# A change to a kernel

A Trainium2 kernel in raw Bass. Each change is traced through the code before it is run; then its result is given, and at the end why.

## The inputs

From the reference program:

~~~python
D_MODEL = 1024
BATCH = 1
SEQ = 512
DEPTH = 2
CHUNK = 64
SC_WIDTH = D_MODEL // 2
SC_KERNEL = 3
GLA_HEADS = 4
GLA_DK = D_MODEL // 2 // GLA_HEADS
GLA_DV = D_MODEL // GLA_HEADS
GLA_RANK = 16
GLA_GATE_NORM = 16.0
CF_KERNEL = 31
MLP_HIDDEN = 4 * D_MODEL
EPS = 1e-6
GLA_KEY = GLA_HEADS * GLA_DK
GLA_VAL = GLA_HEADS * GLA_DV
AB_SPLIT = (SC_WIDTH, SC_WIDTH, SC_WIDTH, GLA_KEY, GLA_KEY, GLA_VAL, GLA_VAL, GLA_RANK)
AB_IN = sum(AB_SPLIT)
AB_MIX = SC_WIDTH + GLA_VAL
kernel_name = "hybrid_shortconv_gla_conformer_trunk"
_drawn_inputs = setup_inputs
def setup_inputs(seed: int = 0) -> dict:
    key = jax.random.key(seed)
    ks = iter(jax.random.split(key, 32))
    ne = (DEPTH + 1) // 2
    no = DEPTH // 2
    D = D_MODEL
    def nrm(shape, scale):
        return jax.random.normal(next(ks), shape, jnp.float32) * scale
    def gain(shape):
        return 1.0 + nrm(shape, 0.02)
    return {
        "x": nrm((BATCH, SEQ, D), 1.0),
        "norm_mix_pre": gain((DEPTH, D)),
        "norm_mix_post": gain((DEPTH, D)),
        "norm_mlp_pre": gain((DEPTH, D)),
        "norm_mlp_post": gain((DEPTH, D)),
        "ab_w_in": nrm((ne, D, AB_IN), D ** -0.5),
        "gla_w_gk2": nrm((ne, GLA_RANK, GLA_KEY), GLA_RANK ** -0.5),
        "gla_b_gk2": nrm((ne, GLA_KEY), 0.01),
        "sc_w_conv": nrm((ne, SC_KERNEL, SC_WIDTH), SC_KERNEL ** -0.5),
        "gla_norm_g": gain((ne, GLA_DV)),
        "ab_w_out": nrm((ne, AB_MIX, D), AB_MIX ** -0.5),
        "cf_w_pw1": nrm((no, D, 2 * D), D ** -0.5),
        "cf_b_pw1": nrm((no, 2 * D), 0.01),
        "cf_w_dw": nrm((no, CF_KERNEL, D), CF_KERNEL ** -0.5),
        "cf_b_dw": nrm((no, D), 0.01),
        "cf_ln_g": gain((no, D)),
        "cf_ln_b": nrm((no, D), 0.01),
        "cf_w_pw2": nrm((no, D, D), D ** -0.5),
        "cf_b_pw2": nrm((no, D), 0.01),
        "mlp_w1": nrm((DEPTH, D, MLP_HIDDEN), D ** -0.5),
        "mlp_w2": nrm((DEPTH, MLP_HIDDEN, D), MLP_HIDDEN ** -0.5),
    }
def setup_inputs(seed=0):
    import zlib
    import numpy as np
    out = dict(_drawn_inputs(seed))
    spreads = {}
    factors = {'norm_mix_post': 2.914,
     'norm_mlp_pre': 3.347,
     'norm_mlp_post': 10.866,
     'gla_b_gk2': 8.0,
     'gla_norm_g': 5.177,
     'cf_b_pw1': 8.0,
     'cf_b_dw': 5.486,
     'cf_ln_g': 24.762,
     'cf_ln_b': 49.831,
     'cf_b_pw2': 35.471}
    for name, (base, spread) in spreads.items():
        noise = np.random.default_rng([zlib.crc32(name.encode()), seed]).standard_normal(out[name].shape)
        drawn = base * np.exp(spread * noise) if base else spread * noise
        out[name] = __import__('jax').numpy.asarray(drawn.astype(out[name].dtype))
    for name, factor in factors.items():
        out[name] = (out[name] * factor).astype(out[name].dtype)
    return out
~~~

## The kernel

This version passes the check below. Parts that the changes do not touch are left out, as marked.

~~~python
from contextlib import ExitStack
import concourse.bass as bass
import numpy as np
from concourse import mybir
P = 128
D = 1024
T = 512
KT = D // P
CHUNK = 64
HEADS = 4
DK = D // 2 // HEADS
DV = D // HEADS
RANK = 16
SCW = D // 2
GATE_NORM = 16.0
CF_K = 31
HID = 4 * D
HT = HID // P
EPS = 1e-6
CP = T // P
LEVELS = 6
VEC_SIZES = [("mix_pre", 2 * KT), ("mix_post", 2 * KT), ("mlp_pre", 2 * KT), ("mlp_post", 2 * KT),
             ("b_pw1", 2 * KT), ("b_dw", KT), ("ln_g", KT), ("ln_b", KT), ("b_pw2", KT),
             ("gla_g", DV // P), ("w_sc", 3 * SCW // P), ("w_dw", CF_K * KT), ("eps", 1), ("zero", 1)]
VEC, _at = {}, 0
for _name, _n in VEC_SIZES:
    VEC[_name] = _at
    _at += _n
NVEC = _at
STAGES = [("in_proj", 36), ("out_proj", 12), ("up0", 32), ("down0", 32), ("pw1", 16), ("pw2", 8),
          ("up1", 32), ("down1", 32)]
FIRST, _at = {}, 0
for _name, _n in STAGES:
    FIRST[_name] = _at
    _at += _n
STEPS = dict(STAGES)
TOTAL_STEPS = _at
RING = 4
AHEAD = 3
def build(nc, x_t, w_in, w_gk2, b_gk2, w_out, w_pw1, w_pw2, w_up, w_down, vecs, squares, masks, out_t):
    fp32, f32r, u8 = mybir.dt.float32, mybir.dt.float32r, mybir.dt.uint8
    ALU, ACT = mybir.AluOpType, mybir.ActivationFunctionType
    ctx = ExitStack()
    with ctx:
        def sb(name, shape, dt=fp32):
            return ctx.enter_context(nc.sbuf_tensor(name, shape, dt))
        def sem(name):
            return ctx.enter_context(nc.semaphore(name))
        x = sb("x", [P, KT, T])
        raw = [sb(f"raw{i}", [P, D]) for i in range(RING)]
        w_hi = [sb(f"w_hi{i}", [P, D], f32r) for i in range(RING)]
        w_lo = [sb(f"w_lo{i}", [P, D], f32r) for i in range(RING)]
# ... lines 53 to 55 left out
        vec = sb("vec", [P, NVEC])
        sq_const = sb("sq_const", [P, 3, P])
        mask = sb("mask", [P, LEVELS * CHUNK + P], u8)
        acc = sb("acc", [P, T])
        work = [sb(f"work{i}", [P, T]) for i in range(2)]
        rs = sb("rs", [P, T])
        r_tok = sb("r_tok", [P, CP])
        e_last = sb("e_last", [P, HEADS, T // CHUNK])
        w_lr = sb("w_lr", [P, KT, RANK])
        with nc.sbuf_tensor("gate", [P, 2 * HEADS, T], fp32) as gate:
            pass
        m_hl = sb("m_hl", [P, RING, 2, T], f32r)
        with ExitStack() as over:
            def mx(name, shape):
                return over.enter_context(nc.sbuf_tensor(name, shape, fp32))
            y_a = mx("y_a", [P, SCW // P, T])
            o = mx("o", [P, 2 * HEADS, T])
            q = mx("q", [P, HEADS, T])
            k = mx("k", [P, HEADS, T])
            b = mx("b", [P, HEADS, T])
            v = mx("v", [P, CP, HEADS * DV])
        with ExitStack() as over:
            def mx(name, shape):
                return over.enter_context(nc.sbuf_tensor(name, shape, fp32))
            u = mx("u", [P, KT, CF_K - 1 + T])
            d = mx("d", [P, KT, T])
            sg = mx("sg", [P, 4, T])
            act_d = mx("act_d", [P, KT, T])
        mid = sb("mid", [P, HT, T])
        scores = x[:, 0:4, :].rearrange("p a (c i) -> p (a c) i", i=P)
        q_lv = x[:, 4:6, :].rearrange("p a n -> p (a n)")
# ... lines 87 to 96 left out
        ones = sq_const[:, 0, :]
        ident = sq_const[:, 1, :]
        tri = sq_const[:, 2, :]
        ps = ctx.enter_context(nc.psum_tensor("ps", [P, 8, 512], fp32))
        def vcol(name, c):
            return vec[:, VEC[name] + c:VEC[name] + c + 1]
        eps = vcol("eps", 0)
# ... lines 104 to 110 left out
        s_whi = sem("s_whi")
        s_wlo = sem("s_wlo")
        s_pe = {n: sem(f"s_pe_{n}") for n, _ in STAGES}
        s_free = sem("s_free")
# ... lines 115 to 158 left out
        s_sig = sem("s_sig")
        s_uw = sem("s_uw")
        s_u1 = sem("s_u1")
        s_cv = sem("s_cv")
        s_lnsq = sem("s_lnsq")
        s_lnadd = sem("s_lnadd")
        s_lnroot = sem("s_lnroot")
        s_lnrs = sem("s_lnrs")
        s_ln = sem("s_ln")
        s_lnp = sem("s_lnp")
        s_z = sem("s_z")
        block = ctx.enter_context(nc.Block())
        def narrow_step_done(step):
            g, j = divmod(step, 4)
            return 7 * g + (j + 1 if j < 3 else 7)
        def narrow_bank_done(g, m):
            return 7 * g + 3 + m + 1
        def wide_bank_done(stage, m):
            return STEPS[stage] - 2 + m + 1
        FREED = {"in_proj": 0, "out_proj": 36, "up0": 44, "down0": 76, "pw1": 84, "pw2": 100,
                 "up1": 108, "down1": 140}
        WIDE = ("out_proj", "down0", "pw2", "down1")
        ORDER = [n for n, _ in STAGES]
        @block.sync
        def _(sp):
            def narrow_group(w, g0, col, i=None, n=0):
                for j in range(4):
                    step = g0 + j if i is None else None
                    src = w[256 * j:256 * j + 256, bass.ds(col, 512)].rearrange("(a p) n -> p a n", p=P)
                    if i is None:
                        if step >= RING:
                            sp.wait_ge(s_wlo, step - RING + 1)
                    else:
                        sp.wait_ge(s_wlo, i * n + (g0 + j - RING + 1))
                    sp.dma_start(raw[j][:, :].rearrange("p (a n) -> p a n", a=2), src).then_inc(s_raw[j], 16)
            sp.dma_start(x[:, 0, :], x_t[0:P, :]).then_inc(s_x[0], 16)
            cols = [1536, 2048, 2560, 3072, 3584, 4096, 0, 1024, 512]
            narrow_group(w_in, 0, cols[0])
            sp.dma_start(sq_const[:, :, :], squares).then_inc(s_const, 16)
            sp.dma_start(mask_in, masks).then_inc(s_const, 16)
            sp.dma_start(w_lr[:, :, :], w_in[:, 4608:4624].rearrange("(a p) n -> p a n", p=P)).then_inc(s_lr_in, 16)
            sp.dma_start(wgk2[0:RANK, :], w_gk2).then_inc(s_gk_in, 16)
            sp.dma_start(wgk2[RANK:RANK + 1, :], b_gk2).then_inc(s_gk_in, 16)
            for g in range(1, 9):
                narrow_group(w_in, 4 * g, cols[g])
            def wide(stage, w, row0, k0, k1):
                base = FIRST[stage]
                with sp.Fori(k0 // 4, k1 // 4) as i:
                    for s in range(4):
                        row = sp.snap(i * 512 + (row0 + s * P))
                        sp.wait_ge(s_wlo, i * 4 + (base + s - RING + 1))
                        sp.dma_start(raw[s][:, :], w[bass.ds(row, P), :]).then_inc(s_raw[s], 16)
            wide("out_proj", w_out, SCW, 0, 8)
            wide("out_proj", w_out, -8 * P, 8, 12)
            sp.wait_ge(s_op, CP)
            sp.dma_start(x[:, :, :], x_t.rearrange("(a p) n -> p a n", p=P)).then_inc(s_x_again, 16)
            def mlp(layer):
                with sp.Fori(0, 8) as i:
                    col = sp.snap(i * 512)
                    narrow_group(w_up[layer], FIRST[f"up{layer}"], col, i, 4)
                wide(f"down{layer}", w_down[layer], 0, 0, HT)
            mlp(0)
            for g, c in enumerate((1024, 0, 1536, 512)):
                narrow_group(w_pw1, FIRST["pw1"] + 4 * g, c)
            wide("pw2", w_pw2, 0, 0, KT)
            mlp(1)
            for m in range(KT):
                sp.wait_ge(s_xnew, 3 * KT + m + 1)
                sp.dma_start(out_t[m * P:(m + 1) * P, :], x[:, m, :]).then_inc(s_out, 16)
            sp.wait_ge(s_out, 16 * KT)
        @block.gpsimd
        def _(pool):
            with pool.Fori(0, TOTAL_STEPS // RING) as i:
                for s in range(RING):
                    pool.wait_ge(s_whi, i * RING + (s + 1))
                    nc.gpsimd.tensor_tensor(w_lo[s][:, :], raw[s][:, :], w_hi[s][:, :].bitcast(fp32),
                                            ALU.subtract).then_inc(s_wlo, 1)
        @block.scalar
        def _(act):
            def w_high(step):
                s = step % RING
                act.wait_ge(s_raw[s], 16 * (step // RING + 1))
                if step >= RING:
                    free = step - RING
                    stage = [n for n in ORDER if FIRST[n] <= free][-1]
                    local = free - FIRST[stage]
                    last = local >= STEPS[stage] - 2
                    done = narrow_step_done(local) if stage not in WIDE else (
                        wide_bank_done(stage, 7) if last else local + 1)
                    act.wait_ge(s_pe[stage], done)
                nc.scalar.activation(w_hi[s][:, :], raw[s][:, :], ACT.Copy).then_inc(s_whi, 1)
            def m_high(src, kk, ready, slot_free):
                if ready is not None:
                    act.wait_ge(*ready)
                if slot_free is not None:
                    act.wait_ge(*slot_free)
                nc.scalar.activation(m_hl[:, kk % RING, 0, :], src, ACT.Copy).then_inc(s_mhi, 1)
            act.dma_start(vec[:, :], vecs).then_inc(s_vec, 16)
            for m in range(1, KT):
                act.dma_start(x[:, m, :], x_t[m * P:(m + 1) * P, :]).then_inc(s_x[m], 16)
            act.wait_ge(s_vec, 16)
            def open_tile(m, o_idx, gain, ready):
                act.wait_ge(*ready)
                nc.scalar.activation(h_hi[:, m, :], x[:, m, :], ACT.Copy, scale=gain).then_inc(s_hhi, 1)
                square_tile(m, 2 * o_idx, x)
            def square_tile(m, norm, src):
                if m >= 3:
                    act.wait_ge(s_acc, 6 * norm + m - 2)
                dst = acc if m == 0 else work[m % 2]
                nc.scalar.activation(dst[:, :], src[:, m, :], ACT.Square).then_inc(s_xsq, 1)
            for m in range(KT):
                if m < 3:
                    w_high(m)
                open_tile(m, 0, vcol("mix_pre", m), (s_x[m], 16))
            def root(norm, bank):
                act.wait_ge(s_ss, norm + 1)
                nc.scalar.activation(r_tok[:, :], ps[:, bank, 0:CP], ACT.Sqrt, bias=eps, scale=1.0 / D).then_inc(s_sqrt, 1)
            def keep_rs(norm):
                act.wait_ge(s_bc, norm + 1)
                nc.scalar.activation(rs[:, :], ps[:, 7, :], ACT.Copy).then_inc(s_rs, 1)
# ... lines 279 to 349 left out
            def mlp(layer):
                up, down = f"up{layer}", f"down{layer}"
                o_idx = 1 if layer == 0 else 3
                mid_done = 6 if layer == 0 else 6 + HT + KT
                mhi0 = 12 if layer == 0 else 12 + HT + KT
                u0, d0 = FIRST[up], FIRST[down]
                for n in range(8):
                    if n == 4:
                        root(2 * o_idx, 7)
                    w_high(u0 + n + AHEAD)
                    if n == 4:
                        keep_rs(2 * o_idx)
                for kk in range(3):
                    m_high(mid[:, kk, :], kk, (s_mid, mid_done + kk + 1), None)
                with act.Fori(1, 4) as i:
                    for n in range(8):
                        s = (n + AHEAD) % RING
                        act.wait_ge(s_raw[s], i * 32 + 16 * ((u0 + n + AHEAD) // RING + 1))
                        if n == 0:
                            act.wait_ge(s_pe[up], i * 14)
                        else:
                            act.wait_ge(s_pe[up], i * 14 + narrow_step_done(n - 1))
                        nc.scalar.activation(w_hi[s][:, :], raw[s][:, :], ACT.Copy).then_inc(s_whi, 1)
                for kk in range(4):
                    w_high(d0 + kk + AHEAD)
                    m_high(mid[:, kk + 3, :], kk + 3, (s_mid, mid_done + kk + 4), (s_pe[down], kk) if kk else None)
                with act.Fori(1, 7) as i:
                    for c in range(4):
                        s = (c + AHEAD) % RING
                        act.wait_ge(s_raw[s], i * 16 + 16 * ((d0 + c + AHEAD) // RING + 1))
                        act.wait_ge(s_pe[down], i * 4 + c)
                        nc.scalar.activation(w_hi[s][:, :], raw[s][:, :], ACT.Copy).then_inc(s_whi, 1)
                        act.wait_ge(s_mid, i * 4 + (mid_done + c + 4))
                        nc.scalar.activation(m_hl[:, s, 0, :], mid[:, bass.ds(i * 4 + (c + 3), 1), :].rearrange("p a n -> p (a n)"),
                                             ACT.Copy).then_inc(s_mhi, 1)
                for kk in range(28, 32):
                    if d0 + kk + AHEAD < TOTAL_STEPS and kk < HT - 1:
                        w_high(d0 + kk + AHEAD)
                    if kk + 3 < HT:
                        m_high(mid[:, kk + 3, :], kk + 3, (s_mid, mid_done + kk + 4), (s_pe[down], kk))
                close(down, o_idx + 1, ("mix_pre", KT) if layer == 0 else None)
            mlp(0)
            p0 = FIRST["pw1"]
            for n in range(16):
                if n == 4:
                    root(4, 7)
                w_high(p0 + n + AHEAD)
                if n == 4:
                    keep_rs(4)
                if n in (5, 13):
                    for t in range(4):
                        c = t + (4 if n == 13 else 0)
                        act.wait_ge(s_free, FREED["pw1"] + 8 * (c // 4) + t + 1)
                        nc.scalar.activation(sg[:, t, :], sg[:, t, :], ACT.Sigmoid, bias=vcol("b_pw1", KT + c)).then_inc(s_sig, 1)
            for m in range(KT):
                act.wait_ge(s_ln, m + 1)
                if m >= 3:
                    act.wait_ge(s_lnadd, m - 2)
                nc.scalar.activation((acc if m == 0 else work[m % 2])[:, :], d[:, m, :], ACT.Square).then_inc(s_lnsq, 1)
            act.wait_ge(s_lnp, 2)
            nc.scalar.activation(rs[:, :], ps[:, 1, :], ACT.Sqrt, bias=eps, scale=1.0 / D).then_inc(s_lnroot, 1)
            def silu_tile(m):
                act.wait_ge(s_z, m + 1)
                nc.scalar.activation(act_d[:, m, :], d[:, m, :], ACT.Silu, bias=vcol("ln_b", m),
                                     scale=vcol("ln_g", m)).then_inc(s_mid, 1)
            mid0 = 6 + HT
            for m in range(3):
# ... lines 417 to 428 left out
        def _(pe):
            PASSES = ((0, 0), (1, 0), (0, 1))
            def h(kk, part):
                return (h_hi, h_lo)[part][:, kk, :]
            def wt(s, part, c, n=P):
                return (w_hi, w_lo)[part][s][:, c:c + n]
            def narrow_group(stage, g, bank0, step_of, bank_free, tokens_out=False, after=None, opening=None, norm=None):
                def product(j, kk, m, passes):
                    c = (kk % 2) * 512
                    for n in passes:
                        wp, hp = PASSES[n]
                        if tokens_out:
                            lhs, rhs = h(kk, hp)[:, m * P:(m + 1) * P], wt(j, wp, c, 512)
                        else:
                            lhs, rhs = wt(j, wp, c + m * P), h(kk, hp)
                        last = nc.tensor.matmul(ps[:, bank0 + m, :], lhs, rhs,
                                                start=(kk == 0 and n == 0), stop=(kk == KT - 1 and n == 2))
                    return last
# ... lines 447 to 477 left out
            def token_sums(norm, bank):
                pe.wait_ge(s_acc, 6 * (norm + 1))
                pe.wait_ge(s_xsq, KT * (norm + 1))
                for t in range(CP):
                    nc.tensor.matmul(ps[:, bank, t:t + 1], acc[:, t * P:(t + 1) * P], ones[:, 0:1], start=True, stop=False)
                    last = nc.tensor.matmul(ps[:, bank, t:t + 1], work[1][:, t * P:(t + 1) * P], ones[:, 0:1], start=False, stop=True)
                last.then_inc(s_ss, 1)
            def broadcast(norm):
                pe.wait_ge(s_diag, norm + 1)
                nc.tensor.matmul(ps[:, 7, :], ones, work[0][:, :], start=True, stop=True).then_inc(s_bc, 1)
# ... lines 488 to 582 left out
            for g in range(9):
                narrow_group("in_proj", g, 0, lambda j: 4 * g + j + 1, lambda m: 4 * (g - 1) + m + 1 if g else None,
                             tokens_out=g in (2, 3), after=gla, opening=0 if g == 0 else None)
            def wide_block(stage, k0, banks_free, mlo0, i=None, start=False, stop=False):
                base = FIRST[stage]
                def product(c, m):
                    for n, (wp, hp) in enumerate(PASSES):
                        last = nc.tensor.matmul(ps[:, m, :], wt(c, wp, m * P), m_hl[:, c, hp, :],
                                                start=(start and c == 0 and n == 0), stop=(stop and c == 3 and n == 2))
                    return last
                for c in range(4):
                    if i is None:
                        pe.wait_ge(s_wlo, base + k0 + c + 1)
                        pe.wait_ge(s_mlo, mlo0 + k0 + c + 1)
                    else:
                        pe.wait_ge(s_wlo, i * 4 + (base + c + 1))
                        pe.wait_ge(s_mlo, i * 4 + (mlo0 + c + 1))
                    if stop and c == 2:
                        continue
                    for m in range(8):
                        if start and c == 0 and banks_free(m) is not None:
                            pe.wait_ge(s_free, banks_free(m))
                        if stop and c == 3:
                            product(2, m)
                            product(3, m).then_inc(s_pe[stage], 1)
                        else:
                            last = product(c, m)
                    if not (stop and c == 3):
                        last.then_inc(s_pe[stage], 1)
            pe.wait_ge(s_osqrt, 1)
            f = FREED["out_proj"]
# ... lines 614 to 618 left out
            def mlp(layer):
                up, down = f"up{layer}", f"down{layer}"
                o_idx = 1 if layer == 0 else 3
                u0, d0 = FIRST[up], FIRST[down]
                fu, fd = FREED[up] - 8, FREED[down] - 8
                narrow_group(up, 0, 0, lambda j: u0 + j + 1, lambda m: fu + m + 1, opening=o_idx)
                token_sums(2 * o_idx, 7)
                narrow_group(up, 1, 4, lambda j: u0 + 4 + j + 1, lambda m: fu + 4 + m + 1, norm=2 * o_idx)
                with pe.Fori(1, 4) as i:
                    for half in range(2):
                        narrow_group(up, None, 4 * half, lambda j: i * 8 + (u0 + 4 * half + j + 1),
                                     lambda m: i * 8 + (fu + 4 * half + m + 1))
                mlo0 = 12 if layer == 0 else 12 + HT + KT
                wide_block(down, 0, lambda m: fd + m + 1, mlo0, start=True)
                with pe.Fori(1, 7) as i:
                    wide_block(down, 0, None, mlo0, i=i)
                wide_block(down, 28, None, mlo0, stop=True)
                token_sums(2 * o_idx + 1, 6)
                broadcast(2 * o_idx + 1)
            mlp(0)
            p0, fp = FIRST["pw1"], FREED["pw1"] - 8
            narrow_group("pw1", 0, 0, lambda j: p0 + j + 1, lambda m: fp + m + 1, opening=2)
            token_sums(4, 7)
            for g in range(1, 4):
                narrow_group("pw1", g, 4 * (g % 2), lambda j: p0 + 4 * g + j + 1, lambda m: fp + 4 * g + m + 1,
                             norm=4 if g == 1 else None)
            pe.wait_ge(s_cv, 1 + KT * (CF_K + 1))
            pe.wait_ge(s_free, FREED["pw2"] - 7)
            nc.tensor.matmul(ps[:, 0, :], ones, acc[:, :], start=True, stop=True).then_inc(s_lnp, 1)
            pe.wait_ge(s_lnadd, KT - 1)
            pe.wait_ge(s_free, FREED["pw2"] - 6)
            nc.tensor.matmul(ps[:, 1, :], ones, acc[:, :], start=True, stop=True).then_inc(s_lnp, 1)
            f2 = FREED["pw2"] - 8
            m2 = 12 + HT
            pe.wait_ge(s_lnroot, 1)
            wide_block("pw2", 0, lambda m: f2 + m + 1, m2, start=True)
            wide_block("pw2", 4, None, m2, stop=True)
            token_sums(5, 6)
            broadcast(5)
            mlp(1)
        @block.vector
        def _(dve):
            def h_low(m, o_idx, gain):
                dve.wait_ge(s_hhi, KT * o_idx + m + 1)
                nc.vector.scalar_tensor_tensor(h_lo[:, m, :], x[:, m, :], gain, h_hi[:, m, :].bitcast(fp32),
                                               ALU.mult, ALU.subtract).then_inc(s_hlo, 1)
            def add_square(m, norm):
                dve.wait_ge(s_xsq, KT * norm + m + 1)
                if m > 1:
                    dve.wait_ge(s_acc, 6 * norm + m - 1)
                nc.vector.tensor_tensor(acc[:, :], acc[:, :], work[m % 2][:, :], ALU.add).then_inc(s_acc, 1)
            def inverse_rms(norm):
                dve.wait_ge(s_sqrt, norm + 1)
                nc.vector.reciprocal(r_tok[:, :], r_tok[:, :]).then_inc(s_inv, 1)
                dve.wait_ge(s_inv, norm + 1)
                on_diagonals(work[0][:, :], r_tok).then_inc(s_diag, 1)
            def on_diagonals(out, per_token):
                return nc.vector.tensor_tensor(out.rearrange("p (t i) -> p t i", i=P),
                                               ident.rearrange("p (a i) -> p a i", a=1).broadcast_to([P, CP, P]),
# ... lines 678 to 865 left out
            def mlp(layer):
                up, down = f"up{layer}", f"down{layer}"
                o_idx = 1 if layer == 0 else 3
                mid_done = 6 if layer == 0 else 6 + HT + KT
                mhi0 = 12 if layer == 0 else 12 + HT + KT
                f_up = FREED[up]
                def evac_group(half, i=None, tile0=0):
                    at = (lambda c, per: c) if i is None else (lambda c, per: i * per + c)
                    g0 = tile0 // 4
                    for m in range(4):
                        dve.wait_ge(s_pe[up], at(narrow_bank_done(g0, m), 14))
                        nc.vector.tensor_tensor(work[m % 2][:, :], ps[:, 4 * half + m, :], rs[:, :], ALU.mult).then_inc(s_free, 1)
                        dve.wait_ge(s_free, at(f_up + tile0 + m + 1, 8))
                        dst = mid[:, tile0 + m, :] if i is None else mid[:, bass.ds(i * 8 + (tile0 + m), 1), :].rearrange("p a n -> p (a n)")
                        nc.vector.scalar_tensor_tensor(dst, work[m % 2][:, :], 0.0, work[m % 2][:, :],
                                                       ALU.max, ALU.mult).then_inc(s_mid, 1)
                inverse_rms(2 * o_idx)
                dve.wait_ge(s_rs, o_idx + 1)
                evac_group(0)
                evac_group(1, tile0=4)
                for kk in range(3):
                    m_low(mid[:, kk, :], kk, mhi0 + kk + 1)
                with dve.Fori(1, 4) as i:
                    evac_group(0, i, 0)
                    evac_group(1, i, 4)
                m_low(mid[:, 3, :], 3, mhi0 + 4)
                with dve.Fori(1, 8) as i:
                    for c in range(4):
                        dve.wait_ge(s_mhi, i * 4 + (mhi0 + c + 1))
                        nc.vector.tensor_tensor(m_hl[:, c, 1, :], mid[:, bass.ds(i * 4 + c, 1), :].rearrange("p a n -> p (a n)"),
                                                m_hl[:, c, 0, :].bitcast(fp32), ALU.subtract).then_inc(s_mlo, 1)
                if layer == 0:
                    close(down, 2, "mlp_post", 0, "mix_pre", KT, None)
                else:
                    close(down, 4, "mlp_post", KT, None, 0, None)
            close("out_proj", 1, "mix_post", 0, "mlp_pre", 0, None)
            mlp(0)
            nc.vector.memset(u[:, :, 0:CF_K - 1], 0.0).then_inc(s_uw, 1)
            inverse_rms(4)
            dve.wait_ge(s_rs, 3)
            nc.vector.memset(acc[:, :], 0.0).then_inc(s_cv, 1)
            f = FREED["pw1"]
            for half in range(2):
                for m in range(4):
                    dve.wait_ge(s_pe["pw1"], narrow_bank_done(2 * half, m))
                    nc.vector.tensor_tensor(sg[:, m, :], ps[:, m, :], rs[:, :], ALU.mult).then_inc(s_free, 1)
                for m in range(4):
                    c = 4 * half + m
                    dve.wait_ge(s_pe["pw1"], narrow_bank_done(2 * half + 1, m))
                    nc.vector.tensor_tensor(work[m % 2][:, :], ps[:, 4 + m, :], rs[:, :], ALU.mult).then_inc(s_free, 1)
                    dve.wait_ge(s_free, f + 8 * half + 4 + m + 1)
                    dve.wait_ge(s_sig, c + 1)
                    nc.vector.scalar_tensor_tensor(u[:, c, CF_K - 1:], work[m % 2][:, :], vcol("b_pw1", c), sg[:, m, :],
                                                   ALU.add, ALU.mult).then_inc(s_u1, 1)
                dve.wait_ge(s_uw, 1)
                dve.wait_ge(s_u1, 4 * half + 4)
                per = CF_K + 1
                base = 1 + 4 * per * half
                with dve.Fori(0, 4) as i:
                    tile = dve.snap(i + 4 * half)
                    wcol = dve.snap(i * CF_K + (VEC["w_dw"] + 4 * half * CF_K))
                    bcol = dve.snap(i + (VEC["b_dw"] + 4 * half))
                    ut = lambda tap: u[:, bass.ds(tile, 1), tap:tap + T].rearrange("p a n -> p (a n)")
                    dt_ = d[:, bass.ds(tile, 1), :].rearrange("p a n -> p (a n)")
                    for n in range(CF_K):
                        if n == 0:
                            nc.vector.tensor_scalar(dt_, ut(0), vec[:, bass.ds(wcol, 1)], vec[:, bass.ds(bcol, 1)],
                                                    ALU.mult, ALU.add).then_inc(s_cv, 1)
                        else:
                            dve.wait_ge(s_cv, i * per + (base + n))
                            nc.vector.scalar_tensor_tensor(dt_, ut(n), vec[:, bass.ds(wcol + n, 1)], dt_,
                                                           ALU.mult, ALU.add).then_inc(s_cv, 1)
                    dve.wait_ge(s_cv, i * per + (base + CF_K))
                    nc.vector.tensor_tensor(acc[:, :], acc[:, :], dt_, ALU.add).then_inc(s_cv, 1)
            dve.wait_ge(s_lnp, 1)
            def add_ln_square(m):
                dve.wait_ge(s_lnsq, m + 1)
                if m > 1:
                    dve.wait_ge(s_lnadd, m - 1)
                nc.vector.tensor_tensor(acc[:, :], acc[:, :], work[m % 2][:, :], ALU.add).then_inc(s_lnadd, 1)
            for m in range(KT):
                nc.vector.scalar_tensor_tensor(d[:, m, :], ps[:, 0, :], -1.0 / D, d[:, m, :], ALU.mult, ALU.add).then_inc(s_ln, 1)
                if m > 1:
                    add_ln_square(m - 1)
            add_ln_square(KT - 1)
            dve.wait_ge(s_lnroot, 1)
            nc.vector.reciprocal(rs[:, :], rs[:, :]).then_inc(s_lnrs, 1)
            dve.wait_ge(s_lnrs, 1)
            for m in range(KT):
                nc.vector.tensor_tensor(d[:, m, :], d[:, m, :], rs[:, :], ALU.mult).then_inc(s_z, 1)
                if m >= 3:
                    m_low(act_d[:, m - 3, :], m - 3, 12 + HT + m - 3 + 1)
            for m in range(KT - 3, KT):
# ... lines 959 to 961 left out
_INS = ["x_t", "w_in", "w_gk2", "b_gk2", "w_out", "w_pw1", "w_pw2", "w_up", "w_down", "vecs", "squares", "masks"]
def _columns(a):
    return np.ascontiguousarray(a.reshape(-1, P).T)
# ... lines 965 to 975 left out
def kernel(**inputs):
# ... lines 977 to 982 left out
             a["cf_ln_g"], a["cf_ln_b"], a["cf_b_pw2"], a["gla_norm_g"], a["sc_w_conv"], dw]
    cols = [_columns(p) for p in parts]
    cols += [np.full((P, 1), EPS, np.float32), np.zeros((P, 1), np.float32)]
    arrays = {"x_t": a["x"][0].T, "w_in": a["ab_w_in"][0], "w_gk2": a["gla_w_gk2"][0], "b_gk2": a["gla_b_gk2"],
              "w_out": a["ab_w_out"][0], "w_pw1": a["cf_w_pw1"][0], "w_pw2": a["cf_w_pw2"][0],
              "w_up": a["mlp_w1"], "w_down": a["mlp_w2"], "vecs": np.concatenate(cols, axis=1),
              "squares": squares, "masks": masks}
    arrays = {n: np.ascontiguousarray(t) for n, t in arrays.items()}
    nc = bacc.Bacc("TRN2", target_bir_lowering=False, num_devices=1)
    args = [nc.dram_tensor(n, arrays[n].shape, mybir.dt.from_np(arrays[n].dtype), kind="ExternalInput").ap() for n in _INS]
    out_t = nc.dram_tensor("out_t", (D, T), mybir.dt.float32, kind="ExternalOutput").ap()
# ... lines 994 to 997 left out
~~~

## The check

Each version is built for the chip and then run in the instruction-level simulator with its race detector on. The run must end, and the outputs must be finite and agree with the reference within bounds. A version can fail by a data race, a semaphore race, a deadlock, NaN or inf, wrong values, a read of memory that it has not written, or a refusal by the build. The simulator fills memory that was never written with NaN and refuses most reads of bytes that still belong to an earlier tile.

## Change 1, to the kernel above

~~~diff
--- before.py
+++ after.py
@@ -19,6 +19,9 @@
 EPS = 1e-6
 CP = T // P
 LEVELS = 6
+PE_TILES = range(4, KT)
+PE_TAPS = {4: 16, 5: 16, 6: CF_K, 7: CF_K}
+BATCH = 4
 VEC_SIZES = [("mix_pre", 2 * KT), ("mix_post", 2 * KT), ("mlp_pre", 2 * KT), ("mlp_post", 2 * KT),
              ("b_pw1", 2 * KT), ("b_dw", KT), ("ln_g", KT), ("ln_b", KT), ("b_pw2", KT),
              ("gla_g", DV // P), ("w_sc", 3 * SCW // P), ("w_dw", CF_K * KT), ("eps", 1), ("zero", 1)]
@@ -66,8 +69,8 @@
             pass
         m_hl = sb("m_hl", [P, RING, 2, T], f32r)
         with ExitStack() as over:
-            def mx(name, shape):
-                return over.enter_context(nc.sbuf_tensor(name, shape, fp32))
+            def mx(name, shape, dt=fp32):
+                return over.enter_context(nc.sbuf_tensor(name, shape, dt))
             y_a = mx("y_a", [P, SCW // P, T])
             o = mx("o", [P, 2 * HEADS, T])
             q = mx("q", [P, HEADS, T])
@@ -75,12 +78,17 @@
             b = mx("b", [P, HEADS, T])
             v = mx("v", [P, CP, HEADS * DV])
         with ExitStack() as over:
-            def mx(name, shape):
-                return over.enter_context(nc.sbuf_tensor(name, shape, fp32))
+            def mx(name, shape, dt=fp32):
+                return over.enter_context(nc.sbuf_tensor(name, shape, dt))
             u = mx("u", [P, KT, CF_K - 1 + T])
             d = mx("d", [P, KT, T])
-            sg = mx("sg", [P, 4, T])
-            act_d = mx("act_d", [P, KT, T])
+            sg = mx("sg", [P, 2, T])
+            diag = mx("diag", [P, 2, 2, BATCH, P], f32r)
+            dw_hi = mx("dw_hi", [P, len(PE_TILES) * CF_K], f32r)
+            dw_lo = mx("dw_lo", [P, len(PE_TILES) * CF_K])
+            with nc.sbuf_tensor("act_d", [P, KT, T], fp32) as act_d:
+                pass
+            u_hl = mx("u_hl", [P, len(PE_TILES), 2, CF_K - 1 + T], f32r)
         mid = sb("mid", [P, HT, T])
         scores = x[:, 0:4, :].rearrange("p a (c i) -> p (a c) i", i=P)
         q_lv = x[:, 4:6, :].rearrange("p a n -> p (a n)")
@@ -160,12 +168,21 @@
         s_uw = sem("s_uw")
         s_u1 = sem("s_u1")
         s_cv = sem("s_cv")
+        s_dwhi = sem("s_dwhi")
+        s_dwlo = sem("s_dwlo")
+        s_uhi = sem("s_uhi")
+        s_ulo = sem("s_ulo")
+        s_diagw = sem("s_diagw")
+        s_tap = sem("s_tap")
+        s_dpe = sem("s_dpe")
+        s_dsum = sem("s_dsum")
+        s_mean = sem("s_mean")
+        s_ln = sem("s_ln")
         s_lnsq = sem("s_lnsq")
-        s_lnadd = sem("s_lnadd")
+        s_lnss = sem("s_lnss")
         s_lnroot = sem("s_lnroot")
-        s_lnrs = sem("s_lnrs")
-        s_ln = sem("s_ln")
-        s_lnp = sem("s_lnp")
+        s_lninv = sem("s_lninv")
+        s_lnbc = sem("s_lnbc")
         s_z = sem("s_z")
         block = ctx.enter_context(nc.Block())
         def narrow_step_done(step):
@@ -178,6 +195,10 @@
         FREED = {"in_proj": 0, "out_proj": 36, "up0": 44, "down0": 76, "pw1": 84, "pw2": 100,
                  "up1": 108, "down1": 140}
         WIDE = ("out_proj", "down0", "pw2", "down1")
+        GLU_READ = {2: 1, 3: 2, 0: 3, 1: 4}
+        BATCHES = [(c, t0, min(BATCH, PE_TAPS[c] - t0)) for c in PE_TILES for t0 in range(0, PE_TAPS[c], BATCH)]
+        DONE01, DONE23 = 2 * CF_K, 4 * CF_K
+        CONV_DVE = KT * CF_K - sum(PE_TAPS.values())
         ORDER = [n for n, _ in STAGES]
         @block.sync
         def _(sp):
@@ -218,8 +239,8 @@
                     narrow_group(w_up[layer], FIRST[f"up{layer}"], col, i, 4)
                 wide(f"down{layer}", w_down[layer], 0, 0, HT)
             mlp(0)
-            for g, c in enumerate((1024, 0, 1536, 512)):
-                narrow_group(w_pw1, FIRST["pw1"] + 4 * g, c)
+            for g in range(4):
+                narrow_group(w_pw1, FIRST["pw1"] + 4 * g, 512 * g)
             wide("pw2", w_pw2, 0, 0, KT)
             mlp(1)
             for m in range(KT):
@@ -228,11 +249,59 @@
             sp.wait_ge(s_out, 16 * KT)
         @block.gpsimd
         def _(pool):
-            with pool.Fori(0, TOTAL_STEPS // RING) as i:
-                for s in range(RING):
-                    pool.wait_ge(s_whi, i * RING + (s + 1))
-                    nc.gpsimd.tensor_tensor(w_lo[s][:, :], raw[s][:, :], w_hi[s][:, :].bitcast(fp32),
-                                            ALU.subtract).then_inc(s_wlo, 1)
+            def low_part(s, count):
+                pool.wait_ge(s_whi, count)
+                nc.gpsimd.tensor_tensor(w_lo[s][:, :], raw[s][:, :], w_hi[s][:, :].bitcast(fp32),
+                                        ALU.subtract).then_inc(s_wlo, 1)
+            def low_parts(first, last):
+                for step in range(first, last):
+                    low_part(step % RING, step + 1)
+            def low_parts_loop(first, last):
+                with pool.Fori(first // RING, last // RING) as i:
+                    for s in range(RING):
+                        low_part(s, i * RING + (s + 1))
+            def u_low(c):
+                pool.wait_ge(s_uhi, c - PE_TILES[0] + 1)
+                hl = u_hl[:, c - PE_TILES[0], :, :]
+                nc.gpsimd.tensor_tensor(hl[:, 1, :], u[:, c, :], hl[:, 0, :].bitcast(fp32), ALU.subtract).then_inc(s_ulo, 1)
+            def diagonals(no):
+                c, t0, n = BATCHES[no]
+                if no >= 2:
+                    pool.wait_ge(s_tap, no - 1)
+                at = (c - PE_TILES[0]) * CF_K + t0
+                for part, w in enumerate((dw_hi[:, :].bitcast(fp32), dw_lo)):
+                    nc.gpsimd.tensor_tensor(diag[:, no % 2, part, 0:n, :],
+                                            ident.rearrange("p (a i) -> p a i", a=1).broadcast_to([P, n, P]),
+                                            w[:, at:at + n].rearrange("p (t a) -> p t a", a=1).broadcast_to([P, n, P]),
+                                            ALU.mult).then_inc(s_diagw, 1)
+            def d_sum(n):
+                if n > 1:
+                    pool.wait_ge(s_dsum, n - 1)
+                pool.wait_ge(s_cv, DONE01 if n == 1 else DONE23)
+                nc.gpsimd.tensor_tensor(acc[:, :], d[:, 0, :] if n == 1 else acc[:, :], d[:, n, :], ALU.add).then_inc(s_dsum, 1)
+            pw2 = FIRST["pw2"]
+            low_parts_loop(0, pw2 - 8)
+            low_parts(pw2 - 8, pw2 - 2)
+            pool.wait_ge(s_dwlo, 1)
+            diagonals(0)
+            diagonals(1)
+            low_parts(pw2 - 2, pw2)
+            u_low(4)
+            u_low(5)
+            low_parts(pw2, pw2 + AHEAD)
+            for no in range(2, len(BATCHES)):
+                diagonals(no)
+                if no == 3:
+                    u_low(6)
+                    u_low(7)
+                if no == 8:
+                    d_sum(1)
+                if no == len(BATCHES) - 5:
+                    d_sum(2)
+                if no == len(BATCHES) - 3:
+                    d_sum(3)
+            low_parts(pw2 + AHEAD, pw2 + RING)
+            low_parts_loop(pw2 + RING, TOTAL_STEPS)
         @block.scalar
         def _(act):
             def w_high(step):
@@ -389,6 +458,14 @@
                         m_high(mid[:, kk + 3, :], kk + 3, (s_mid, mid_done + kk + 4), (s_pe[down], kk))
                 close(down, o_idx + 1, ("mix_pre", KT) if layer == 0 else None)
             mlp(0)
+            def sigmoids(g):
+                for t in range(2):
+                    act.wait_ge(s_free, FREED["pw1"] + 4 * g + t + 1)
+                    nc.scalar.activation(sg[:, t, :], sg[:, t, :], ACT.Sigmoid, bias=vcol("b_pw1", KT + 2 * g + t)).then_inc(s_sig, 1)
+            def u_high(c):
+                act.wait_ge(s_uw, 1)
+                act.wait_ge(s_u1, c + 1)
+                nc.scalar.activation(u_hl[:, c - PE_TILES[0], 0, :], u[:, c, :], ACT.Copy).then_inc(s_uhi, 1)
             p0 = FIRST["pw1"]
             for n in range(16):
                 if n == 4:
@@ -396,18 +473,25 @@
                 w_high(p0 + n + AHEAD)
                 if n == 4:
                     keep_rs(4)
-                if n in (5, 13):
-                    for t in range(4):
-                        c = t + (4 if n == 13 else 0)
-                        act.wait_ge(s_free, FREED["pw1"] + 8 * (c // 4) + t + 1)
-                        nc.scalar.activation(sg[:, t, :], sg[:, t, :], ACT.Sigmoid, bias=vcol("b_pw1", KT + c)).then_inc(s_sig, 1)
+                if n == 6:
+                    nc.scalar.activation(dw_hi[:, :], vec[:, VEC["w_dw"] + PE_TILES[0] * CF_K:VEC["w_dw"] + KT * CF_K],
+                                         ACT.Copy).then_inc(s_dwhi, 1)
+                if n in (5, 9, 13):
+                    sigmoids(n // 4 - 1)
+                if n == 13:
+                    u_high(4)
+                    u_high(5)
+            sigmoids(3)
+            u_high(6)
+            u_high(7)
+            for c in PE_TILES:
+                act.wait_ge(s_tap, sum(1 for no in BATCHES if no[0] <= c))
+                nc.scalar.activation(d[:, c, :], ps[:, c - PE_TILES[0], :], ACT.Identity, bias=vcol("b_dw", c)).then_inc(s_dpe, 1)
             for m in range(KT):
                 act.wait_ge(s_ln, m + 1)
-                if m >= 3:
-                    act.wait_ge(s_lnadd, m - 2)
-                nc.scalar.activation((acc if m == 0 else work[m % 2])[:, :], d[:, m, :], ACT.Square).then_inc(s_lnsq, 1)
-            act.wait_ge(s_lnp, 2)
-            nc.scalar.activation(rs[:, :], ps[:, 1, :], ACT.Sqrt, bias=eps, scale=1.0 / D).then_inc(s_lnroot, 1)
+                nc.scalar.activation(act_d[:, m, :], d[:, m, :], ACT.Square).then_inc(s_lnsq, 1)
+            act.wait_ge(s_lnss, 1)
+            nc.scalar.activation(r_tok[:, :], ps[:, 5, 0:CP], ACT.Sqrt, bias=eps, scale=1.0 / D).then_inc(s_lnroot, 1)
             def silu_tile(m):
                 act.wait_ge(s_z, m + 1)
                 nc.scalar.activation(act_d[:, m, :], d[:, m, :], ACT.Silu, bias=vcol("ln_b", m),
@@ -583,7 +667,7 @@
             for g in range(9):
                 narrow_group("in_proj", g, 0, lambda j: 4 * g + j + 1, lambda m: 4 * (g - 1) + m + 1 if g else None,
                              tokens_out=g in (2, 3), after=gla, opening=0 if g == 0 else None)
-            def wide_block(stage, k0, banks_free, mlo0, i=None, start=False, stop=False):
+            def wide_block(stage, k0, banks_free, mlo0, i=None, start=False, stop=False, bank7=None):
                 base = FIRST[stage]
                 def product(c, m):
                     for n, (wp, hp) in enumerate(PASSES):
@@ -602,6 +686,8 @@
                     for m in range(8):
                         if start and c == 0 and banks_free(m) is not None:
                             pe.wait_ge(s_free, banks_free(m))
+                        if bank7 is not None and c == 0 and m == 7:
+                            pe.wait_ge(*bank7)
                         if stop and c == 3:
                             product(2, m)
                             product(3, m).then_inc(s_pe[stage], 1)
@@ -639,19 +725,43 @@
             p0, fp = FIRST["pw1"], FREED["pw1"] - 8
             narrow_group("pw1", 0, 0, lambda j: p0 + j + 1, lambda m: fp + m + 1, opening=2)
             token_sums(4, 7)
-            for g in range(1, 4):
-                narrow_group("pw1", g, 4 * (g % 2), lambda j: p0 + 4 * g + j + 1, lambda m: fp + 4 * g + m + 1,
-                             norm=4 if g == 1 else None)
-            pe.wait_ge(s_cv, 1 + KT * (CF_K + 1))
-            pe.wait_ge(s_free, FREED["pw2"] - 7)
-            nc.tensor.matmul(ps[:, 0, :], ones, acc[:, :], start=True, stop=True).then_inc(s_lnp, 1)
-            pe.wait_ge(s_lnadd, KT - 1)
-            pe.wait_ge(s_free, FREED["pw2"] - 6)
-            nc.tensor.matmul(ps[:, 1, :], ones, acc[:, :], start=True, stop=True).then_inc(s_lnp, 1)
+            narrow_group("pw1", 1, 4, lambda j: p0 + 4 + j + 1, lambda m: fp + 4 + m + 1, norm=4)
+            for g in (2, 3):
+                narrow_group("pw1", g, 4 * (g % 2), lambda j: p0 + 4 * g + j + 1,
+                             lambda m: FREED["pw1"] + 4 * (g - 2) + GLU_READ[m])
+            pe.wait_ge(s_free, FREED["pw1"] + 12)
+            for no, (c, t0, n) in enumerate(BATCHES):
+                i = c - PE_TILES[0]
+                if t0 == 0:
+                    pe.wait_ge(s_ulo, i + 1)
+                for j, (wp, up_) in enumerate(PASSES):
+                    if j < 2:
+                        pe.wait_ge(s_diagw, 2 * no + j + 1)
+                    for t in range(n):
+                        last = nc.tensor.matmul(ps[:, i, :], diag[:, no % 2, wp, t, :], u_hl[:, i, up_, t0 + t:t0 + t + T],
+                                                start=(t0 + t == 0 and j == 0), stop=(t0 + t == PE_TAPS[c] - 1 and j == 2))
+                last.then_inc(s_tap, 1)
+            pe.wait_ge(s_free, FREED["pw2"])
+            pe.wait_ge(s_dsum, 3)
+            nc.tensor.matmul(ps[:, 4, :], ones, acc[:, :], start=True, stop=False)
+            pe.wait_ge(s_dpe, 3)
+            nc.tensor.matmul(ps[:, 4, :], ones, d[:, 6, :], start=False, stop=False)
+            pe.wait_ge(s_cv, CONV_DVE)
+            nc.tensor.matmul(ps[:, 4, :], ones, d[:, 4, :], start=False, stop=False)
+            nc.tensor.matmul(ps[:, 4, :], ones, d[:, 5, :], start=False, stop=False)
+            pe.wait_ge(s_dpe, 4)
+            nc.tensor.matmul(ps[:, 4, :], ones, d[:, 7, :], start=False, stop=True).then_inc(s_mean, 1)
+            for m in range(KT):
+                pe.wait_ge(s_lnsq, m + 1)
+                for t in range(CP):
+                    last = nc.tensor.matmul(ps[:, 5, t:t + 1], act_d[:, m, t * P:(t + 1) * P], ones[:, 0:1],
+                                            start=(m == 0), stop=(m == KT - 1))
+            last.then_inc(s_lnss, 1)
+            pe.wait_ge(s_lninv, 2)
+            nc.tensor.matmul(ps[:, 7, :], ones, work[0][:, :], start=True, stop=True).then_inc(s_lnbc, 1)
             f2 = FREED["pw2"] - 8
             m2 = 12 + HT
-            pe.wait_ge(s_lnroot, 1)
-            wide_block("pw2", 0, lambda m: f2 + m + 1, m2, start=True)
+            wide_block("pw2", 0, lambda m: f2 + m + 1, m2, start=True, bank7=(s_z, KT))
             wide_block("pw2", 4, None, m2, stop=True)
             token_sums(5, 6)
             broadcast(5)
@@ -902,57 +1012,62 @@
             mlp(0)
             nc.vector.memset(u[:, :, 0:CF_K - 1], 0.0).then_inc(s_uw, 1)
             inverse_rms(4)
+            f = FREED["pw1"]
+            def glu(g):
+                bank0 = 4 * (g % 2)
+                if g:
+                    dve.wait_ge(s_u1, 2 * g)
+                for m in (2, 3, 0, 1):
+                    dve.wait_ge(s_pe["pw1"], narrow_bank_done(g, m))
+                    out = sg[:, m - 2, :] if m >= 2 else work[m][:, :]
+                    nc.vector.tensor_tensor(out, ps[:, bank0 + m, :], rs[:, :], ALU.mult).then_inc(s_free, 1)
+                for m in range(2):
+                    c = 2 * g + m
+                    dve.wait_ge(s_free, f + 4 * g + 2 + m + 1)
+                    dve.wait_ge(s_sig, c + 1)
+                    nc.vector.scalar_tensor_tensor(u[:, c, CF_K - 1:], work[m][:, :], vcol("b_pw1", c), sg[:, m, :],
+                                                   ALU.add, ALU.mult).then_inc(s_u1, 1)
+            def first_taps(c, done):
+                dve.wait_ge(s_uw, 1)
+                dve.wait_ge(s_u1, c + 2)
+                for t in (c, c + 1):
+                    nc.vector.tensor_scalar(d[:, t, :], u[:, t, 0:T], vcol("w_dw", t * CF_K), vcol("b_dw", t),
+                                            ALU.mult, ALU.add).then_inc(s_cv, 1)
+            def taps(c, t0, t1, done):
+                with dve.Fori(t0, t1) as i:
+                    for t in (0, 1):
+                        at = dve.snap(i + (VEC["w_dw"] + (c + t) * CF_K))
+                        dve.wait_ge(s_cv, i * 2 + (done - 2 * t0 - 1 + t))
+                        nc.vector.scalar_tensor_tensor(d[:, c + t, :], u[:, c + t, bass.ds(i, T)], vec[:, bass.ds(at, 1)],
+                                                       d[:, c + t, :], ALU.mult, ALU.add).then_inc(s_cv, 1)
+            lo0 = PE_TILES[0] * CF_K
+            dve.wait_ge(s_dwhi, 1)
+            nc.vector.tensor_tensor(dw_lo[:, :], vec[:, VEC["w_dw"] + lo0:VEC["w_dw"] + KT * CF_K],
+                                    dw_hi[:, :].bitcast(fp32), ALU.subtract).then_inc(s_dwlo, 1)
             dve.wait_ge(s_rs, 3)
-            nc.vector.memset(acc[:, :], 0.0).then_inc(s_cv, 1)
-            f = FREED["pw1"]
-            for half in range(2):
-                for m in range(4):
-                    dve.wait_ge(s_pe["pw1"], narrow_bank_done(2 * half, m))
-                    nc.vector.tensor_tensor(sg[:, m, :], ps[:, m, :], rs[:, :], ALU.mult).then_inc(s_free, 1)
-                for m in range(4):
-                    c = 4 * half + m
-                    dve.wait_ge(s_pe["pw1"], narrow_bank_done(2 * half + 1, m))
-                    nc.vector.tensor_tensor(work[m % 2][:, :], ps[:, 4 + m, :], rs[:, :], ALU.mult).then_inc(s_free, 1)
-                    dve.wait_ge(s_free, f + 8 * half + 4 + m + 1)
-                    dve.wait_ge(s_sig, c + 1)
-                    nc.vector.scalar_tensor_tensor(u[:, c, CF_K - 1:], work[m % 2][:, :], vcol("b_pw1", c), sg[:, m, :],
-                                                   ALU.add, ALU.mult).then_inc(s_u1, 1)
-                dve.wait_ge(s_uw, 1)
-                dve.wait_ge(s_u1, 4 * half + 4)
-                per = CF_K + 1
-                base = 1 + 4 * per * half
-                with dve.Fori(0, 4) as i:
-                    tile = dve.snap(i + 4 * half)
-                    wcol = dve.snap(i * CF_K + (VEC["w_dw"] + 4 * half * CF_K))
-                    bcol = dve.snap(i + (VEC["b_dw"] + 4 * half))
-                    ut = lambda tap: u[:, bass.ds(tile, 1), tap:tap + T].rearrange("p a n -> p (a n)")
-                    dt_ = d[:, bass.ds(tile, 1), :].rearrange("p a n -> p (a n)")
-                    for n in range(CF_K):
-                        if n == 0:
-                            nc.vector.tensor_scalar(dt_, ut(0), vec[:, bass.ds(wcol, 1)], vec[:, bass.ds(bcol, 1)],
-                                                    ALU.mult, ALU.add).then_inc(s_cv, 1)
-                        else:
-                            dve.wait_ge(s_cv, i * per + (base + n))
-                            nc.vector.scalar_tensor_tensor(dt_, ut(n), vec[:, bass.ds(wcol + n, 1)], dt_,
-                                                           ALU.mult, ALU.add).then_inc(s_cv, 1)
-                    dve.wait_ge(s_cv, i * per + (base + CF_K))
-                    nc.vector.tensor_tensor(acc[:, :], acc[:, :], dt_, ALU.add).then_inc(s_cv, 1)
-            dve.wait_ge(s_lnp, 1)
-            def add_ln_square(m):
-                dve.wait_ge(s_lnsq, m + 1)
-                if m > 1:
-                    dve.wait_ge(s_lnadd, m - 1)
-                nc.vector.tensor_tensor(acc[:, :], acc[:, :], work[m % 2][:, :], ALU.add).then_inc(s_lnadd, 1)
+            glu(0)
+            first_taps(0, 0)
+            taps(0, 1, 13, 2)
+            glu(1)
+            taps(0, 13, 25, 26)
+            glu(2)
+            taps(0, 25, CF_K, 50)
+            first_taps(2, 62)
+            taps(2, 1, 9, 64)
+            glu(3)
+            taps(2, 9, CF_K, 80)
+            dve.wait_ge(s_dpe, 2)
+            taps(4, PE_TAPS[4], CF_K, DONE23)
+            dve.wait_ge(s_mean, 1)
             for m in range(KT):
-                nc.vector.scalar_tensor_tensor(d[:, m, :], ps[:, 0, :], -1.0 / D, d[:, m, :], ALU.mult, ALU.add).then_inc(s_ln, 1)
-                if m > 1:
-                    add_ln_square(m - 1)
-            add_ln_square(KT - 1)
+                nc.vector.scalar_tensor_tensor(d[:, m, :], ps[:, 4, :], -1.0 / D, d[:, m, :], ALU.mult, ALU.add).then_inc(s_ln, 1)
             dve.wait_ge(s_lnroot, 1)
-            nc.vector.reciprocal(rs[:, :], rs[:, :]).then_inc(s_lnrs, 1)
-            dve.wait_ge(s_lnrs, 1)
+            nc.vector.reciprocal(r_tok[:, :], r_tok[:, :]).then_inc(s_lninv, 1)
+            dve.wait_ge(s_lninv, 1)
+            on_diagonals(work[0][:, :], r_tok).then_inc(s_lninv, 1)
+            dve.wait_ge(s_lnbc, 1)
             for m in range(KT):
-                nc.vector.tensor_tensor(d[:, m, :], d[:, m, :], rs[:, :], ALU.mult).then_inc(s_z, 1)
+                nc.vector.tensor_tensor(d[:, m, :], d[:, m, :], ps[:, 7, :], ALU.mult).then_inc(s_z, 1)
                 if m >= 3:
                     m_low(act_d[:, m - 3, :], m - 3, 12 + HT + m - 3 + 1)
             for m in range(KT - 3, KT):
@@ -983,8 +1098,9 @@
              a["cf_ln_g"], a["cf_ln_b"], a["cf_b_pw2"], a["gla_norm_g"], a["sc_w_conv"], dw]
     cols = [_columns(p) for p in parts]
     cols += [np.full((P, 1), EPS, np.float32), np.zeros((P, 1), np.float32)]
+    pw1 = a["cf_w_pw1"][0].reshape(D, 2, 4, D // 4).transpose(0, 2, 1, 3).reshape(D, 2 * D)
     arrays = {"x_t": a["x"][0].T, "w_in": a["ab_w_in"][0], "w_gk2": a["gla_w_gk2"][0], "b_gk2": a["gla_b_gk2"],
-              "w_out": a["ab_w_out"][0], "w_pw1": a["cf_w_pw1"][0], "w_pw2": a["cf_w_pw2"][0],
+              "w_out": a["ab_w_out"][0], "w_pw1": pw1, "w_pw2": a["cf_w_pw2"][0],
               "w_up": a["mlp_w1"], "w_down": a["mlp_w2"], "vecs": np.concatenate(cols, axis=1),
               "squares": squares, "masks": masks}
     arrays = {n: np.ascontiguousarray(t) for n, t in arrays.items()}
~~~

### Trace

1. Diff in order.
 - Constants: `PE_TILES` is 4..7, `PE_TAPS` is 16, 16, 31, 31, `BATCH` is 4.
 - SBUF: `sg` shrinks to 2 tiles. `diag`, `dw_hi`, `dw_lo` and `u_hl` are new, and `act_d` shares bytes with `u_hl`.
 - Semaphores: `s_dwhi`, `s_dwlo`, `s_uhi`, `s_ulo`, `s_diagw`, `s_tap`, `s_dpe`, `s_dsum`, `s_mean`, `s_lnss`, `s_lninv`, `s_lnbc` are new. `s_lnadd`, `s_lnrs`, `s_lnp` go.
 - Sync: the pw1 column order becomes `512 * g`.
 - Pool: low parts are split around `diagonals`, `u_low` and `d_sum`.
 - Scalar: `sigmoids(g)` at n 5, 9, 13; `dw_hi` at n 6; `u_high`; bias copy of banks 0..3; squares into `act_d`; root into `r_tok`.
 - Tensor: `bank7` wait, pw1 group waits, 24 conv batches in banks 0..3, mean in bank 4, sums in bank 5, broadcast in bank 7.
 - Vector: `glu`, `first_taps`, `taps`, `dw_lo`, new layer norm tail.
 - Host: `w_pw1` columns permuted.

2. Space. The overlay holds u 17344, d 16384, sg 4096, diag 8192, dw_hi 496, dw_lo 496 and u_hl 17344 bytes, 64352 in all. `mid` is 65536 and the first overlay (8192+16384+3*8192+16384) is also 65536, so the high-water mark does not grow. `act_d` at 16384 lies inside the bytes of `u_hl`.

3. Host permutation. `reshape(D, 2, 4, 256).transpose(0, 2, 1, 3)` puts value columns 256g.. and then gate columns 256g.. in group g. Banks m=0,1 hold value tiles 2g, 2g+1 and banks m=2,3 hold gate tiles 2g, 2g+1. `sg[:, m - 2, :]` for m>=2 and the bias column `KT + 2 * g + t` agree with that.

4. Pool step counts. FIRST["pw2"] = 36+12+32+32+16 = 128. The pieces are 0..119, 120..125, 126..127, 128..130, 131, and 132..199 through `Fori(33, 50)`. Every step appears once, and each waits `s_whi` at step+1.

5. Batches. Counts are 4, 4, 8, 8, so 24. For no=0 the tensor queue waits `s_diagw` 1, then 2. For no=23 it waits 47, then 48. Pool rewrites slot no%2 after `s_tap >= no-1`, which is the end of batch no-2. The scalar copy of tile 4 waits `s_tap` 4, tile 5 waits 8, tile 7 waits 24. Each diagonal is identity times a per-partition tap, and both operands of the tap matmul are f32r. These counts hold.

6. Vector tap counts. `first_taps(0)` brings `s_cv` to 2. In `taps(0, 1, 13, 2)`, i=1 waits 1, then 2; i=12 waits 23, then 24, and the end is 26. The next ranges end at 50 and 62; tiles 2 and 3 then reach 64, 80 and 124. Tiles 4 and 5 add 30, giving 154, and `CONV_DVE` = 248-94 = 154.

7. PSUM. Group 2 rewrites banks 2, 3, 0, 1 after `s_free` 85, 86, 87, 88, which matches the order `(2, 3, 0, 1)` in `glu(0)`. Conv banks 0..3 wait for 84+12 = 96, the last read of `glu(2)`. Bank 4 waits for 100. Does pw2 overwrite bank 7 while Vector still multiplies by it? `bank7=(s_z, KT)` holds that matmul back until all eight multiplies are complete.

8. Could that `bank7` wait lock against `m_low`? Vector issues its eighth `s_z` increment after `m_low` of tile 3, and tile 3 needs only the fourth slot of `m_hl`. The scalar lines that drive it are partly left out, so only the vector side is settled here.

9. Now the start of pw1 across engines, since the new `dw_hi` path ties Scalar and Vector both ways. Vector's program after `mlp(0)` runs the memset of `u`, `inverse_rms(4)`, then `dve.wait_ge(s_dwhi, 1)`, the `dw_lo` subtract, `dve.wait_ge(s_rs, 3)`, and only then `glu(0)`. The definitions in between emit nothing.

10. Who raises `s_dwhi`? One instruction: the scalar activation into `dw_hi` under `if n == 6:`. Scalar's order before it is as follows. n=0..3 are `w_high(115)` to `w_high(118)`. n=4 is `root(4, 7)`, `w_high(119)`, `keep_rs(4)`. n=5 is `w_high(120)`, then `if n in (5, 9, 13): sigmoids(n // 4 - 1)`, which is `sigmoids(0)`. n=6 comes after all of that.

11. What does `sigmoids(0)` wait for? At t=0 it runs `act.wait_ge(s_free, FREED["pw1"] + 4 * g + t + 1)`, which is 84+0+0+1 = 85. Can `s_free` reach 85 without `glu(0)`? The printed increments of `s_free` are all on Vector's evacuations. The layout of `FREED` gives 84 at the end of down0, and group 1 of pw1 waits up to 76+4+3+1 = 84 for the close of down0. Number 85 is the first read in `glu(0)`, bank 2 into `sg[:, 0, :]`. The left-out `close` would have to produce an extra increment, and then the exact waits `f + 4 * g + 2 + m + 1` and the PE bank waits of the passing code would mean something else. The count stands.

12. So the cycle is closed. Scalar at n=5 waits for `s_free` 85, which only `glu(0)` supplies. Vector waits for `s_dwhi` 1, which only Scalar's n=6 supplies. Each sequencer takes its own stream in program order, so the activation at n=6 cannot pass the wait at n=5, nor `glu(0)` the wait on `s_dwhi`. The Trainium skill, on debugging hangs, lists an unsatisfiable set of semaphore waits as a usual cause of a kernel-level hang.

13. Could another engine break it? Tensor fills banks 4..7 with group 1 after `keep_rs(4)`, then group 2 waits `s_free` 85 as well. Pool passes step 120, then stalls, because `w_high(121)` is never issued. Sync stalls on `s_wlo` soon after. None of them writes `s_dwhi` or `s_free`. In the earlier version Vector had no `s_dwhi` wait, so its `sg` evacuation fed the sigmoid wait at n=5.

14. Remaining places, briefly. `act_d` squares overwrite `u_hl` only after `s_ln`, which follows `s_mean`, which follows every tap matmul. `s_lninv` goes 1 then 2 on Vector alone, and Tensor waits for 2. `d_sum` reads tiles 0..3 after 62 or 124. No earlier failure appears: before pw1 the only changed behaviour is Pool's unrolled low parts, which keep their counts.

15. Weighing. No operand seen is illegal for its engine, and no race is found ahead of pw1. The mutual wait between Scalar at n=5 and Vector ahead of `glu(0)` does not depend on timing, so it is met on every schedule, before any convolution batch can finish. The forecast is a deadlock early in pw1.

Verdict before the run: it deadlocks (chance of passing: 3 in 100).

### Result

The version deadlocked.

~~~text
DeadlockException: Deadlock detected!
simulate(): machine quiescent with 55 timeline(s) still parked — deadlock:
  core 0 I-1259: parked on SemWait { wait: SyncWait { sync_type: semaphore, id: 127, ant_name: Some("s_free"), wait_mode: sem_ge_imm, wait_value: Some(85), wait_reg: None }, receive_overhead_ns: 8 }
  core 0 I-311: parked on SemWait { wait: SyncWait { sync_type: semaphore, id: 118, ant_name: Some("s_wlo"), wait_mode: sem_ge_imm, wait_value: Some(122), wait_reg: None }, receive_overhead_ns: 0 }
  core 0 I-4399: parked on SemWait { wait: SyncWait { sync_type: semaphore, id: 127, ant_name: Some("s_free"), wait_mode: sem_ge_imm, wait_value: Some(87), wait_reg: None }, receive_overhead_ns: 29 }
[cut]
~~~

## Trying a fix

Steps 10 to 12 found it: `s_free` 85 is Scalar's wait at n=5, 87 Tensor's for bank 0, and `s_wlo` 122 Sync's for step 125; the rest is cut. Issuing `dw_hi` at n=5, ahead of `sigmoids(0)`, cures it. Separately, repeated starts clear bank 5's partial sums.

~~~diff
--- before.py
+++ after.py
@@ -474,5 +474,5 @@
                 if n == 4:
                     keep_rs(4)
-                if n == 6:
+                if n == 5:
                     nc.scalar.activation(dw_hi[:, :], vec[:, VEC["w_dw"] + PE_TILES[0] * CF_K:VEC["w_dw"] + KT * CF_K],
                                          ACT.Copy).then_inc(s_dwhi, 1)
@@ -752,7 +752,8 @@
             pe.wait_ge(s_dpe, 4)
             nc.tensor.matmul(ps[:, 4, :], ones, d[:, 7, :], start=False, stop=True).then_inc(s_mean, 1)
-            for m in range(KT):
-                pe.wait_ge(s_lnsq, m + 1)
-                for t in range(CP):
+            for t in range(CP):
+                for m in range(KT):
+                    if t == 0:
+                        pe.wait_ge(s_lnsq, m + 1)
                     last = nc.tensor.matmul(ps[:, 5, t:t + 1], act_d[:, m, t * P:(t + 1) * P], ones[:, 0:1],
                                             start=(m == 0), stop=(m == KT - 1))
~~~

Scalar's earlier waits need only group 1's first step and Vector's `inverse_rms(4)`, so `s_dwhi` rises before wait 85. The deadlock hid a fault: four columns started in bank 5 at m=0, each start clearing the others' written-bits, so m=1 overwrote three. Finishing each column first avoids that. Counts and bytes stay. The left-out scalar lines around `silu_tile` could still lock against `bank7`; otherwise a pass is likely. Chance of passing: 82 in 100.

The patched version passed the check.

The run confirms that the patched version ends with right values; it was not run on a chip. The `dw_hi` hunk cures the lock with no wait added. The bank 5 hunk, tested by no run alone, holds three columns until all squares are done. "clear bank 5's partial sums": bits are cleared, not data. "need only": `root(4, 7)` also needs `token_sums(4, 7)`, `keep_rs(4)` the broadcast and each `w_high` its DMA; none of these needs `s_dwhi`.

## Why change 1 failed

The rule comes from the code: each engine's stream runs its waits in program order, so an increment behind a wait that needs it never comes. A chip would hang too (not run): the Trainium skill on debugging hangs names an unsatisfiable set of semaphore waits as a cause. For bank 5, a start clears the bits of its whole bank in the quadrants written; `token_sums` is safe because it finishes each column before the next start.

The trace in hindsight. The forecast was right. Steps 9 to 12 decided it, by listing both streams in order. Step 11 leaned on the left-out `close` for the count of 84.

Step 13 is false where it says "group 2 waits `s_free` 85 as well": 85 belongs to bank 2, and the first wait of group 2 is likely 87, that of bank 0. Its claim about when Tensor fills banks 4..7 rested on left-out lines of `narrow_group`.

Steps 7 and 14 never tested bank 5. There four columns each use `start=(m == 0)` in one bank while all stay open; by the Trainium skill on PSUM each start clears the bank's bits, so columns 0 to 2 would lose their m=0 term.

Step 14 is also false where it says that before pw1 the only changed behaviour is Pool's unrolled low parts: `low_parts_loop(0, pw2 - 8)` covers steps 0 to 119 in a loop, and the unrolled parts begin at step 120, inside pw1, which starts at step 112.

To carry over. When a change adds a wait on one engine ahead of work that another engine already waits for, write both streams in program order and check that the new semaphore's increment does not stand behind that other wait, directly or through a third engine.
